# A change to a kernel

A Trainium2 kernel in raw Bass. Each change is traced through the code before it is run; then its result is given, and at the end why.

## The inputs

From the reference program:

~~~python
D_MODEL = 1024
BATCH = 1
SEQ = 512
DEPTH = 1
N_HEADS = 16
HEAD_DIM = D_MODEL // N_HEADS
N_MIXERS = 2
CHUNK = 64
LEFT_CHUNKS = 8
BAND = (LEFT_CHUNKS + 1) * CHUNK
REL_CLIP = 128
N_REL = (CHUNK - 1) + REL_CLIP + 1
Q_BLOCK = 128
D_FF = int(math.ceil(D_MODEL * 8 / 3 / 256) * 256)
N_A_LAYERS = (DEPTH + N_MIXERS - 1) // N_MIXERS
RMS_EPS = 1e-6
N_BRANCH = 4
BRANCH_WIDTH = 512
EPS = 1e-6
GM_GROUPS = 4
GM_CHUNK = 128
GM_GROUP_DIM = BRANCH_WIDTH // GM_GROUPS
DSA_HEADS = 4
DSA_HEAD_DIM = BRANCH_WIDTH // DSA_HEADS
DSA_LATENT = 128
IDX_HEADS = 4
IDX_DIM = 64
TOPK_MAX = 256
CONV_WIDTH = 3
FOX_HEADS = 4
FOX_HEAD_DIM = BRANCH_WIDTH // FOX_HEADS
W = BRANCH_WIDTH
IN_SPLITS = (
    W, W, W,
    W, DSA_LATENT, IDX_HEADS * IDX_DIM, IDX_DIM, IDX_HEADS, W,
    W, W, W, W,
    W, W, W, FOX_HEADS, W,
    N_BRANCH * D_MODEL,
)
IN_WIDTH = sum(IN_SPLITS)
_drawn_inputs = setup_inputs
def setup_inputs(seed=0):
    out = dict(first_inputs(seed))
    for name, value in second_inputs(seed + 1).items():
        if name != "x":
            out[name + "_2"] = value
    return out
def setup_inputs(seed=0):
    import zlib
    import numpy as np
    out = dict(_drawn_inputs(seed))
    spreads = {}
    factors = {'g_post_mix': 3.314,
     'g_pre_ffn': 3.199,
     'g_post_ffn': 4.819,
     'norm_g_2': 4.023,
     'gm_ln_g_2': 28.183,
     'gm_ln_b_2': 64.0,
     'gm_b_s_2': 6.193,
     'dsa_kv_g_2': 22.882,
     'dsa_w_uk_2': 4.159,
     'fox_b_f_2': 50.424}
    for name, (base, spread) in spreads.items():
        noise = np.random.default_rng([zlib.crc32(name.encode()), seed]).standard_normal(out[name].shape)
        drawn = base * np.exp(spread * noise) if base else spread * noise
        out[name] = __import__('jax').numpy.asarray(drawn.astype(out[name].dtype))
    for name, factor in factors.items():
        out[name] = (out[name] * factor).astype(out[name].dtype)
    return out
~~~

## The kernel

This version passes the check below. Parts that the changes do not touch are left out, as marked.

~~~python
from contextlib import ExitStack
import numpy as np
import concourse.bass as bass
from concourse import mybir
F32 = mybir.dt.float32
F32R = mybir.dt.float32r
ACT = mybir.ActivationFunctionType
ALU = mybir.AluOpType
AX_X = mybir.AxisListType.X
P = 128
S = 512
TT = S // P
D = 1024
KD = D // P
# ... lines 15 to 21 stand in the diff
QUADS = 2
QK2 = GU[0] // 2
ST = S // 2
W = 512
KW = W // P
# ... lines 27 to 31 left out
NEG = -1e30
# ... lines 33 to 35 left out
RING = 2
PARTS = 4
# ... lines 38 to 49 left out
QK_HEADS = P // HD
WHOLE, SUM_1, SUM_2, PLAIN_22, SUM_3, PLAIN_21, SUM_4 = range(7)
# ... lines 52 to 58 stand in the diff
    def add(name, blocks, uses):
        nonlocal n, e, open_blocks
# ... lines 61 to 108 left out
FIRST, USE, DONE = plan()
N_OPERANDS = len(DONE)
def places():
    slot, loads, at, ordinary, count = {}, {}, {}, 0, [0] * 4
# ... lines 113 to 116 left out
        loads[b] = count[where]
# ... lines 118 to 133 left out
    split_at, last = {}, {}
    for b in range(N_OPERANDS):
        split_at[b] = RING if b == FIRST["a_v"][0] else (b - (b > FIRST["a_v"][0])) % RING
        last[b] = max((o for o in range(b) if split_at[o] == split_at[b]), default=None)
    return slot, loads, at, split_at, last
SLOT, LOADS, STREAM_AT, SPLIT_AT, BEFORE = places()
N_BLOCKS = len(STREAM_AT)
UNITS = [("mha", h, t) for h in range(HEADS) for t in range(TT)]
UNITS += [("fox", h, t) for h in range(BH) for t in range(TT)]
UNITS += [("dsa", h, t) for h in range(BH) for t in range(TT)]
U_FOX = HEADS * TT
U_DSA = U_FOX + BH * TT
# ... lines 146 to 162 left out
def build(nc, dram, out):
    ctx = ExitStack()
    with ctx:
        def sb(name, shape, dt=F32):
            return ctx.enter_context(nc.sbuf_tensor(name, shape, dt))
        def sem(name):
            return ctx.enter_context(nc.semaphore(name))
# ... lines 170 to 172 left out
        xT_hi = sb("xT_hi", [P, KD, S], F32R)
        xT_lo = sb("xT_lo", [P, KD, S], F32R)
# ... lines 175 to 180 left out
        act_lo = sb("act_lo", [P, 3 * KW, S], F32R)
# ... lines 182 to 192 left out
        negmax = sb("negmax", [P, 4])
        psums = sb("psums", [P, 4])
# ... lines 195 to 202 left out
        def view(at, *shape):
            n = int(np.prod(shape))
            v = arena[:, at:at + n]
            if len(shape) == 2:
                v = v.rearrange("p (a b) -> p a b", b=shape[1])
            if len(shape) == 3:
                v = v.rearrange("p (a b c) -> p a b c", b=shape[1], c=shape[2])
            return v
        SOFT = 9992
# ... lines 212 to 222 stand in the diff
        xn = view(4096, 2, D)
        junk = view(6144, D)
        sg = view(7168, 2, S)
# ... lines 226 to 272 left out
        pair = (slice(0, HD), slice(HD, P))
        mT_hi, mT_lo = act_hi[:, KW:3 * KW, :], act_lo[:, KW:3 * KW, :]
        bank = [ctx.enter_context(nc.psum_tensor(f"bank{i}", [P, S], F32)) for i in range(4)]
        sc = [ctx.enter_context(nc.psum_tensor(f"sc{i}", [P, S], F32)) for i in range(2)]
        tp = ctx.enter_context(nc.psum_tensor("tp", [P, S], F32))
        ob = ctx.enter_context(nc.psum_tensor("ob", [P, S], F32))
# ... lines 279 to 283 left out
        w_half = [sem(f"w_half{i}") for i in range(RING)]
        first_gain = sem("first_gain")
        w_rounded, w_split, w_used = sem("w_rounded"), sem("w_split"), sem("w_used")
        bank_full = sem("bank_full")
        bank_free = [sem(f"bank_free{i}") for i in range(4)]
        x_tile = [sem(f"x_tile{t}") for t in range(TT)]
        gains_loaded, gpost_loaded, const_loaded = sem("gains_loaded"), sem("gpost_loaded"), sem("const_loaded")
        x2_spilled, x2_loaded, aconst_loaded, out_stored = sem("x2_spilled"), sem("x2_loaded"), sem("aconst_loaded"), sem("out_stored")
# ... lines 292 to 305 stand in the diff
        o_free, o_rounded = sem("o_free"), sem("o_rounded")
        olat_ready, ydsa_ready = sem("olat_ready"), sem("ydsa_ready")
# ... lines 308 to 324 left out
        def freed(e):
            return bank_free[e % 4], e // 4 + 1
# ... lines 327 to 336 left out
        def step(steps, n):
            for _ in range(n):
                next(steps, None)
        def step_between(steps, n, *others):
            for _ in range(n):
                next(steps, None)
                for other in others:
                    next(other, None)
# ... lines 345 to 359 left out
        O_FOX = HEADS // 2
# ... lines 361 to 363 left out
        def _(sp):
            def load(b):
                where = SLOT[b]
                if b >= RING:
                    before = max(o for o in range(b) if SLOT[o] == where)
                    for f in range(QUADS):
                        if before == FIRST[f"quad{f}"] + PLAIN_22:
                            sp.wait_ge(w_summed, 4 * f + 3)
                    sp.wait_ge(w_split, PARTS * (before + 1))
                sp.dma_start(w_raw[where], stream[STREAM_AT[b], :, :]).then_inc(w_loaded[where], 16)
            def loads(b, end):
                for o in range(b, end):
                    load(o)
# ... lines 377 to 395 left out
            sp.dma_start(g_first[:, :], dram["g_first"].partition_broadcast(P)).then_inc(first_gain, 16)
# ... lines 397 to 399 left out
            sp.dma_start(x_sb[:, 3, :], x_tok[:, 3, :]).then_inc(x_tile[3], 16)
            sp.dma_start(g_post[:, :], dram["g_post_mix"].partition_broadcast(P)).then_inc(gpost_loaded, 16)
# ... lines 402 to 408 stand in the diff
                loads(FIRST[f"gu{f}"], FIRST[f"quad{f}"])
                load_quad(f)
            loads(FIRST["gu2"], FIRST["gu2"] + 2)
            sp.wait_ge(lhs_split, len(LHS) * QK2 * QUADS)
            sp.dma_start(g_post[:, :], dram["g_post_ffn"].partition_broadcast(P)).then_inc(gpost_loaded, 16)
            sp.dma_start(g_first[:, :], dram["norm_g"].partition_broadcast(P)).then_inc(gains_loaded, 16)
# ... lines 415 to 418 left out
            sp.dma_start(g_post[:, 0:W], dram["ln_g"].partition_broadcast(P)).then_inc(gpost_loaded, 16)
            sp.dma_start(g_post[:, W:2 * W], dram["ln_b"].partition_broadcast(P)).then_inc(gpost_loaded, 16)
# ... lines 421 to 446 left out
        def _(pool):
# ... lines 448 to 456 left out
            def reciprocal_roots(*names):
                for n, (name, _) in enumerate(NORMS):
# ... lines 459 to 473 stand in the diff
            nc.gpsimd.memset(tri, 1.0).then_inc(tri_made, 1)
            pool.wait_ge(tri_made, 1)
# ... lines 476 to 488 left out
        def _(act):
            def split_parts(b):
                if b >= N_OPERANDS:
                    return
                if b >= RING:
                    if b in LOADS:
                        act.wait_ge(w_loaded[SLOT[b]], 16 * LOADS[b])
                    for f in range(QUADS):
                        if b - FIRST[f"quad{f}"] in (SUM_1, SUM_2, SUM_3, SUM_4):
                            act.wait_ge(w_summed, 4 * f + 1 + (SUM_1, SUM_2, SUM_3, SUM_4).index(b - FIRST[f"quad{f}"]))
                    if BEFORE[b] is not None:
                        block_done(act, BEFORE[b])
                    else:
                        act.wait_ge(folded, 8 * (QUADS + 1))
                for i in range(PARTS):
                    if b < RING and i in (0, PARTS // 2):
                        act.wait_ge(w_loaded[b] if i else w_half[b], 16)
                    cols = part_columns(i)
                    nc.scalar.activation(w_hi[SPLIT_AT[b]][:, cols], w_raw[SLOT[b]][:, cols], ACT.Copy).then_inc(w_rounded, 1)
                    yield
            def split(b):
                step(split_parts(b), PARTS)
            def read_out(dst, e, func=ACT.Copy):
                act.wait_ge(bank_full, e + 1)
                nc.scalar.activation(dst, bank[e % 4][:, :], func).then_inc(bank_free[e % 4], 1)
# ... lines 514 to 525 left out
            def norms(r, squares_b, early, late=None):
# ... lines 527 to 559 left out
                    squares_x(3)
# ... lines 561 to 606 stand in the diff
            parts = split_parts(0)
# ... lines 608 to 624 left out
            for h in range(2):
                b = FIRST[f"v{h}"]
# ... lines 627 to 670 stand in the diff
            split(FIRST["wo0"] + 3)
            def squares_wo1(t):
                act.wait_ge(bank_full, USE["wo1"] + t + 1)
                sum_squares("post1b", t, bank[(USE["wo1"] + t) % 4][:, :])
            norms(1, squares_wo1, FIRST["wo1"] + 2, FIRST["wo1"] + 3)
            def round_lhs(f, p, *names):
                for name in names:
                    if name in sums:
                        act.wait_ge(x_summed, 4 * (QK2 * f + p) + 1 + ("s3", "s1", "s2", "s4").index(name))
                    nc.scalar.activation(lhs_hi[name][:, p, :], lhs_raw[name], ACT.Copy).then_inc(lhs_rounded, 1)
# ... lines 681 to 918 left out
        def _(dve):
            def split_parts(b):
                if b >= N_OPERANDS:
                    return
                for i in range(PARTS):
                    dve.wait_ge(w_rounded, PARTS * b + i + 1)
                    cols = part_columns(i)
                    nc.vector.tensor_tensor(w_lo[SPLIT_AT[b]][:, cols], w_raw[SLOT[b]][:, cols], w_hi[SPLIT_AT[b]][:, cols].bitcast(F32),
                                            ALU.subtract).then_inc(w_split, 1)
                    yield
            def split(b):
                step(split_parts(b), PARTS)
# ... lines 931 to 969 left out
            def norms(r, src, add_b, gain_b, early, late=None):
# ... lines 971 to 1002 left out
                else:
# ... lines 1004 to 1030 left out
                    split_xT(pre, 2)
                    scale(3)
# ... lines 1033 to 1040 stand in the diff
                        s = s_ring[:, i % 4, 0:nk]
                        if kind == "fox":
# ... lines 1043 to 1070 stand in the diff
                        dve.wait_ge(p_ready, u + 1)
                        nc.vector.reciprocal(rinv[:, u % 4:u % 4 + 1], psums[:, u % 4:u % 4 + 1]).then_inc(rinv_ready, 1)
                        dve.wait_ge(rinv_ready, u + 1)
                        nc.vector.tensor_scalar(s_ring[:, u % 4, 0:nk], s_ring[:, u % 4, 0:nk], rinv[:, u % 4:u % 4 + 1], None,
                                                ALU.mult).then_inc(pn_ready, 1)
                    if o_done_early and lo <= i - 5 < hi:
                        o_done_early(i - 5)
                    yield
# ... lines 1079 to 1100 left out
            def pair_out(u):
                if u % (2 * TT) == 2 * TT - 1:
                    hp = u // (2 * TT)
# ... lines 1104 to 1136 stand in the diff
                dve.wait_ge(sumsq_done, SCOL["post1" + "ab"[h], t] + 1)
# ... lines 1138 to 1145 stand in the diff
            split(FIRST["wo0"] + 3)
            norms(1, m_sb, lambda t: None, lambda t: gain_wo(1, t), FIRST["wo1"] + 2, FIRST["wo1"] + 3)
            def add_down(h, t):
                e = USE[f"down{h}"] + t
                dve.wait_ge(folded, 8 + 16)
                dve.wait_ge(bank_full, e + 1)
                part = m_sb[:, t, W * h:W * h + W]
                nc.vector.tensor_tensor(part, part, bank[e % 4][:, :], ALU.add).then_inc(bank_free[e % 4], 1)
            def gain_down(h, t):
                dve.wait_ge(gpost_loaded, 32)
                dve.wait_ge(*freed(USE[f"down{h}"] + t))
# ... lines 1157 to 1526 left out
        def _(pe):
# ... lines 1528 to 1537 left out
            def feature_chunk(b, e, c, kc, rhs_hi, rhs_lo, tok=slice(0, S), full=True, steps=None, at=(), arriving=False):
                for k in range(kc):
# ... lines 1540 to 1544 left out
                    if full and k == kc - 1:
                        last.then_inc(bank_full, 1)
                    if k in at:
                        step(steps, 1)
            def feature_major(b, e, chunks, kc, rhs_hi, rhs_lo, steps=None, at=((),) * 4):
                for c in range(chunks):
                    open_bank(e + c)
                    feature_chunk(b, e + c, c, kc, rhs_hi, rhs_lo, steps=steps, at=at[c], arriving=c == 0)
# ... lines 1553 to 1565 stand in the diff
                        w = slice(at, at + wid)
                        tok = slice(P * t, P * t + P)
                        last = product(bank[(e + t) % 4][:, 0:wid], lhs_hi[:, k0 + k, tok], lhs_lo[:, k0 + k, tok], w_hi[SPLIT_AT[b]][:, w],
                                       w_lo[SPLIT_AT[b]][:, w], k0 + k == 0, k0 + k == total - 1)
                        if k == kc - 1 and i == len(counts) - 1:
                            last.then_inc(bank_full, 1)
                        if k == kc - 1 and i < len(counts) - 1 and t == TT - 1:
                            last.then_inc(w_used, 1)
                        if after:
                            after(i, t, k)
# ... lines 1576 to 1584 left out
            def tiles_ready(name, t):
                pe.wait_ge(xT_split, 2 * (TT * pre_use[name] + t))
# ... lines 1587 to 1591 left out
            def first_products():
# ... lines 1593 to 1606 left out
                def rest_of_w(i, t):
                    for k in range(KW):
                        if t == 0:
                            pe.wait_ge(w_split, PARTS * i + k + 1)
                        tok = slice(P * t, P * t + P)
# ... lines 1612 to 1638 left out
                for i in (0, 1):
# ... lines 1640 to 1646 stand in the diff
                    if i < hi:
                        kind, h, t = UNITS[i]
                        score_parts, _ = operands(h, t)
                        if i >= 2:
                            if UNITS[i - 2][0] == "fox":
                                pe.wait_ge(sc_free, i - 2 - U_FOX + 1)
                            else:
                                pe.wait_ge(s_ready, i - 1)
                        for n, (q, k) in enumerate(score_parts):
                            last = nc.tensor.matmul(sc[i % 2][:, 0:P * (t + 1)], q, k, start=n == 0, stop=n == len(score_parts) - 1)
                        last.then_inc(sc_ready, 1)
                    if lo <= i - 3 < hi:
                        u = i - 3
                        t = UNITS[u][2]
                        pe.wait_ge(pn_ready, u + 1)
                        if u >= 1:
                            pe.wait_ge(pT_ready, u)
# ... lines 1664 to 1680 stand in the diff
            def keep_warm(n):
                for _ in range(n):
                    nc.tensor.matmul(bank[3][:, 0:P], ident[:, :], ident[:, :], start=True, stop=True)
# ... lines 1684 to 1686 left out
            transpose_tile("pre0", 1, (0,))
            first_products()
# ... lines 1689 to 1719 stand in the diff
                for t in (2, 3):
                    transpose_tile("pre1", t)
                    yield
            last_tiles = last_transposes()
            for half in range(2):
                tok = slice(S // 2 * half, S // 2 * half + S // 2)
                for i in range(2):
# ... lines 1727 to 1732 left out
                    for c in range(2):
                        if half == 0:
                            open_bank(e + c)
                        at = ((), (((6,), (4,))[c]))[i] if half == 0 else ()
                        feature_chunk(b, e + c, c, KD, xT_hi, xT_lo, tok, full=half == 1, steps=last_tiles, at=at,
                                      arriving=half == 0 and c == 0)
            def quad(f):
                b = FIRST[f"quad{f}"]
                last_uses = USE[f"gu{f + 1}"] - 4
                for i, name in enumerate(LHS):
                    o, where = b + i, QUAD_BANK[i]
                    opens = where not in QUAD_BANK[:i]
                    for r in range(2):
# ... lines 1746 to 1749 left out
                        for k in range(QK2):
                            if r == 0:
                                pe.wait_ge(w_split, PARTS * o + k + 1)
                                pe.wait_ge(lhs_split, lhs_at(f, k if name == "a11" else QK2 - 1, name))
                            tok = slice(P * r, P * r + P)
# ... lines 1755 to 1757 left out
            for f in range(QUADS + 1):
                for i in range(0 if f else 2, GU[f]):
# ... lines 1760 to 1773 stand in the diff
            def small_products():
# ... lines 1775 to 1799 left out
                for t in range(1, TT):
                    for h in range(IDX_H):
                        n = PREP_IDX + IDX_H * (t - 1) + h
                        pe.wait_ge(prep_free, n - 1)
                        tok, keys = slice(P * t, P * t + P), slice(0, P * (t + 1))
# ... lines 1805 to 1846 left out
            fox = attention(U_FOX, U_DSA, fox_operands, TT, lambda g: pe.wait_ge(o_free, O_FOX + g), lambda g: None)
# ... lines 1848 to 1856 left out
            def dsa_finish(g):
                pe.wait_ge(olat_ready, g + 1)
                nc.tensor.matmul(ob[:, :], wuv[:, g, :], olat, start=True, stop=True).then_inc(ydsa_ready, 1)
# ... lines 1860 to 1866 left out
            pe.wait_ge(prep_free, N_PREP)
# ... lines 1868 to 1874 stand in the diff
            token_major(FIRST["out1"], USE["out1"], (4, 4), W, mT_hi, mT_lo, order=[(i, t) for i in range(2) for t in range(TT - 1)])
            tok = slice(P * (TT - 1), P * TT)
            for part in range(2):
                e = USE["out1"] + TT - 1 + part
                open_bank(e)
                for k in range(KD):
                    b, at = FIRST["out1"] + k // KW, W * (k % KW) + W // 2 * part
# ... lines 1882 to 1884 left out
                last.then_inc(bank_full, 1)
def pack_rows(w, rows, cols):
    part = w[rows][:, cols].reshape(-1, P, len(cols)).transpose(1, 0, 2)
    chunks = max(part.shape[1], KD // 2)
    out = np.zeros((P, chunks, BLK // chunks), w.dtype)
    out[:, :part.shape[1], :len(cols)] = part
    return out.reshape(P, BLK)
def weight_stream(a):
    blocks = []
    r = lambda *x: np.concatenate([np.arange(*p) for p in x])
    w_qkv, w_in = a["w_qkv"][0], a["w_in_2"][0]
    every = np.arange(D)
    def token_blocks(w, rows, cols, step=4):
        for k in range(0, len(rows), step * P):
            blocks.append(pack_rows(w, rows[k:k + step * P], cols))
# ... lines 1900 to 1906 stand in the diff
    w_down, at = a["w_down"][0], 0
    for f, count in enumerate(GU):
        for i in range(at, at + count):
# ... lines 1910 to 1939 left out
    for br in ORDER:
        n = BRANCH[br]
        for half in range(2):
            for i in range(2):
                at = col["gates"][0] + D * n + W * half + 256 * i
# ... lines 1945 to 1948 left out
    assert len(blocks) == N_BLOCKS, (len(blocks), N_BLOCKS)
    return np.stack(blocks)
def kernel(**inputs):
# ... lines 1952 to 1958 stand in the diff
        "bias": a["rel_bias"][0][:, clip],
# ... lines 1960 to 1971 left out
    feeds, dram = {}, {}
    for name, v in arrays.items():
        v = np.ascontiguousarray(v)
        feeds[f"in_{name}"] = v
        dram[name] = nc.dram_tensor(f"in_{name}", v.shape, mybir.dt.from_np(v.dtype), kind="ExternalInput").ap()
# ... lines 1977 to 1980 left out
~~~

## The check

Each version is built for the chip and then run in the instruction-level simulator with its race detector on. The run must end, and the outputs must be finite and agree with the reference within bounds. A version can fail by a data race, a semaphore race, a deadlock, NaN or inf, wrong values, a read of memory that it has not written, or a refusal by the build. The simulator fills memory that was never written with NaN and refuses most reads of bytes that still belong to an earlier tile.

## Change 1, to the kernel above

~~~diff
--- before.py
+++ after.py
@@ -15,7 +15,7 @@
 HEADS, HD = 16, 64
 CHUNK = 64
 REL_CLIP = 128
-BIAS_W = 2 * P
+BIAS_W = S
 FF = 2816
 FC = FF // P
 GU = (8, 8, 6)
@@ -52,7 +52,8 @@
 LHS = ("a11", "s1", "s2", "s4", "s3", "a12", "a22")
 LHS_STEP = {"a11": 0, "s3": 1, "s1": 2, "s2": 3, "s4": 4, "a12": 5, "a22": 6}
 QUAD_BANK = (0, 2, 1, 2, 1, 0, 1)
-MHA_AT, MHA_FIRST_AT, PAIR_AT, ONE_AT = (2, 4, 6, 7), (3, 5, 7), (0, 4), (0,)
+MHA_AT, MHA_FIRST_AT, PAIR_AT, ONE_AT = (1, 3, 5, 7), (3, 5, 7), (0, 4), (0,)
+TAIL_AT = (0, 2, 3, 5, 6, 8, 10, 11, 13, 14), (0, 2, 4, 5, 7, 8)
 SMALL_AT = (((0, 1, 3, 4, 6), (0, 3, 5, 7)), ((0, 3, 6), (0, 4)), ((0, 4), (0, 4)), ((), ()))
 def plan():
     first, use, done, n, e, open_blocks = {}, {}, [], 0, 0, 0
@@ -212,11 +213,11 @@
         q_st = [act_hi[:, KD + 2 * i:KD + 2 * i + 2, :] for i in range(2)]
         k_st = [act_lo[:, KD + 2 * i:KD + 2 * i + 2, :] for i in range(2)]
         k_lo = [[part[:, KD - 2 + i, :] for part in (act_hi, act_lo)] for i in range(2)]
-        v_wide = view(0, TT, HEADS * P)
-        v_place = [v_wide[:, t, :].rearrange("p (a w) -> p a w", w=2 * P) for t in range(TT)]
-        biases = view(8192, 4, BIAS_W)
+        v = view(0, TT, HEADS * HD)
+        biases = [view(at, BIAS_W) for at in (SOFT + 4 * S, SOFT + 5 * S, SOFT + 6 * S, 9088)]
         s_ring = view(SOFT, 4, S)
         pT = view(SOFT + 4 * S, 3, S)
+        head_pT_at = [4096 + 1664 * i for i in range(3)]
         oT_hi, oT_lo = act_hi[:, 0:KD, :], act_lo[:, 0:KD, :]
         m_sb = view(0, TT, D)
         m_gained = view(9216, TT, D)
@@ -292,14 +293,14 @@
         latent_loaded = sem("latent_loaded")
         cum_stored, cum_loaded = sem("cum_stored"), sem("cum_loaded")
         qi_rounded, ki_rounded = sem("qi_rounded"), sem("ki_rounded")
-        v_zeroed = sem("v_zeroed")
         masks_made, ident_made, tri_made = sem("masks_made"), sem("ident_made"), sem("tri_made")
         sumsq_done, var_begun, var_done, rstd_done = sem("sumsq_done"), sem("var_begun"), sem("var_done"), sem("rstd_done")
         gained, x_updated, xn_done = sem("gained"), sem("x_updated"), sem("xn_done")
         xpose_done, xT_rounded, xT_split = sem("xpose_done"), sem("xT_rounded"), sem("xT_split")
         bias_loaded = [sem(f"bias_loaded{i}") for i in range(4)]
         bias_ready = sem("bias_ready")
-        q_rounded, k_rounded, first_split = sem("q_rounded"), sem("k_rounded"), sem("first_split")
+        q_rounded, k_rounded, first_split, k_split = sem("q_rounded"), sem("k_rounded"), sem("first_split"), sem("k_split")
+        k_doubled = [sem(f"k_doubled{c}") for c in range(QK_HEADS)]
         sc_ready, sc_free, part_done, s_ready = sem("sc_ready"), sem("sc_free"), sem("part_done"), sem("s_ready")
         max_ready, p_ready, rinv_ready, pn_ready = sem("max_ready"), sem("p_ready"), sem("rinv_ready"), sem("pn_ready")
         tp_ready, pT_ready, pv_done = sem("tp_ready"), sem("pT_ready"), sem("pv_done")
@@ -402,7 +403,17 @@
             sp.dma_start(kvg[:, :], dram["kvg"].partition_broadcast(P)).then_inc(const_loaded, 16)
             sp.dma_start(bf[:, :], dram["bf"].partition_broadcast(P)).then_inc(const_loaded, 16)
             sp.dma_start(convw[:, :, :], dram["convw"]).then_inc(const_loaded, 16)
-            loads(RING, FIRST["gu0"])
+            loads(RING, FIRST["qk0"] + 3)
+            for i in range(HEADS // QK_HEADS):
+                for c in range(QK_HEADS):
+                    if c:
+                        sp.wait_ge(*freed(USE[f"qk{i}"]))
+                    else:
+                        sp.wait_ge(k_split, i + 1)
+                    for k in (k_st[i % 2][:, c, :], k_lo[i % 2][c]):
+                        sp.dma_start(k[pair[1 - c], :], k[pair[c], :]).then_inc(k_doubled[c], 16)
+                load(FIRST[f"qk{i}"] + 3)
+            loads(FIRST["wo0"] + 3, FIRST["gu0"])
             sp.wait_ge(xn_done, 2 * TT)
             sp.dma_start(g_first[:, :], dram["g_pre_ffn"].partition_broadcast(P)).then_inc(gains_loaded, 16)
             for f in range(QUADS):
@@ -459,15 +470,10 @@
                     if name in names:
                         pool.wait_ge(var_done, n + 1)
                         nc.gpsimd.tensor_tensor(rstd[:, n:n + 1], var[:, n:n + 1], minus_half[:, :], ALU.pow).then_inc(rstd_done, 1)
-            for t in (0, 1):
-                nc.gpsimd.memset(v_wide[:, t, :], 0.0).then_inc(v_zeroed, 1)
             reciprocal_roots("pre0")
-            pool.wait_ge(xpose_done, 2 * TT)
-            for t in (2, 3):
-                nc.gpsimd.memset(v_wide[:, t, :], 0.0).then_inc(v_zeroed, 1)
             for h in range(HEADS):
                 pool.wait_ge(bias_loaded[h % 4], 16 * (h // 4 + 1))
-                nc.gpsimd.memset(biases[0:CHUNK, h % 4, BIAS_W - CHUNK:BIAS_W], NEG).then_inc(bias_ready, 1)
+                nc.gpsimd.memset(biases[h % 4][0:CHUNK, BIAS_W - CHUNK:BIAS_W], NEG).then_inc(bias_ready, 1)
             reciprocal_roots("post1", "pre1")
             reciprocal_roots("post2", "pre2")
             pool.wait_ge(x_updated, 2 * TT)
@@ -561,46 +567,49 @@
                 round_xT(name, 3)
             def attention(lo, hi, o_done):
                 for i in range(lo, hi + 7):
-                    if lo <= i - 6 < hi:
-                        o_done(i - 6)
+                    u = i - 7 if lo < U_FOX else i - 6
+                    if lo <= u < hi:
+                        o_done(u)
                     if i < hi:
                         kind, h, t = UNITS[i]
                         nk = P * (t + 1)
                         if kind == "mha" and t == 0:
                             bias_load(h + 2)
-                        if kind == "fox" or (kind == "mha" and t >= 2):
+                        if kind == "fox":
                             act.wait_ge(sc_ready, i + 1)
-                            if i >= 4:
-                                act.wait_ge(tp_ready, i - 3)
-                        if kind == "mha" and t >= 2:
-                            act.wait_ge(bias_ready, h + 1)
-                            nc.scalar.activation(s_ring[:, i % 4, 0:nk - BIAS_W], sc[i % 2][:, 0:nk - BIAS_W], ACT.Identity,
-                                                 bias=biases[:, h % 4, 0:1], scale=HD ** -0.5).then_inc(part_done, 1)
-                        if kind == "fox":
+                            act.wait_ge(tp_ready, i - 3)
                             nc.scalar.activation(s_ring[:, i % 4, 0:nk], sc[i % 2][:, 0:nk], ACT.Identity,
                                                  bias=cumq[:, t, h:h + 1], scale=BD ** -0.5).then_inc(sc_free, 1)
                     if lo <= i - 1 < hi:
                         u = i - 1
                         nk = P * (UNITS[u][2] + 1)
-                        act.wait_ge(max_ready, u + 1)
+                        if u < U_FOX:
+                            act.wait_ge(s_ready, u + 1)
+                        else:
+                            act.wait_ge(max_ready, u - U_FOX + 1)
                         if u >= 4:
                             act.wait_ge(rinv_ready, u - 3)
                         nc.scalar.activation(s_ring[:, u % 4, 0:nk], s_ring[:, u % 4, 0:nk], ACT.Exp, bias=negmax[:, u % 4:u % 4 + 1],
-                                             accum_out=psums[:, u % 4:u % 4 + 1]).then_inc(p_ready, 1)
+                                             scale=-1.0 if u < U_FOX else 1.0, accum_out=psums[:, u % 4:u % 4 + 1]).then_inc(p_ready, 1)
                     if lo <= i - 3 < hi:
                         u = i - 3
-                        nk = P * (UNITS[u][2] + 1)
+                        kind, h, t = UNITS[u]
+                        nk = P * (t + 1)
                         act.wait_ge(tp_ready, u + 1)
-                        if u >= 3:
+                        if kind == "mha":
+                            if h >= 3:
+                                act.wait_ge(pv_done, 2 * TT * ((h - 3) // 2 + 1))
+                            nc.scalar.activation(view(head_pT_at[h % 3] + P * t, t + 1, 3 * P)[:, :, 0:P], tp[:, 0:nk].rearrange("p (j s) -> p j s", s=P),
+                                                 ACT.Copy).then_inc(pT_ready, 1)
+                        else:
                             act.wait_ge(pv_done, u - 2)
-                        nc.scalar.activation(pT[:, u % 3, 0:nk], tp[:, 0:nk], ACT.Copy).then_inc(pT_ready, 1)
+                            nc.scalar.activation(pT[:, u % 3, 0:nk], tp[:, 0:nk], ACT.Copy).then_inc(pT_ready, 1)
                     yield
             def bias_load(h):
                 if h < HEADS:
                     if h >= 4:
                         act.wait_ge(s_ready, TT * (h - 3))
-                        act.wait_ge(part_done, 2 * (h - 3))
-                    act.dma_start(biases[:, h % 4, :], dram["bias"][h, :, :]).then_inc(bias_loaded[h % 4], 16)
+                    act.dma_start(biases[h % 4], dram["bias"][h, :, :]).then_inc(bias_loaded[h % 4], 16)
             def first_squares(t):
                 act.wait_ge(x_tile[t], 16)
                 sum_squares("pre0", t, x_sb[:, t, :])
@@ -627,44 +636,40 @@
                 split(b + 2)
                 for t in range(TT):
                     e = USE[f"v{h}"] + t
-                    act.wait_ge(v_zeroed, TT)
-                    act.wait_ge(bank_full, e + 1)
-                    for c in range(QK_HEADS):
-                        last = nc.scalar.activation(v_place[t][:, 4 * h:4 * h + 4, (P + HD) * c:(P + HD) * c + HD],
-                                                    bank[e % 4][:, :].rearrange("p (a w) -> p a w", w=P)[:, :, HD * c:HD * c + HD], ACT.Copy)
-                    last.then_inc(bank_free[e % 4], 1)
+                    read_out(v[:, t, W * h:W * h + W], e)
                 split(b + 3)
             def pair_out(u):
                 if u % (2 * TT) == 2 * TT - 1:
                     act.wait_ge(pv_done, u + 1)
                     nc.scalar.activation(oT_hi[:, u // (2 * TT), :], ob[:, :], ACT.Copy).then_inc(o_rounded, 1)
             def queries_out(i):
+                e = USE[f"qk{i}"] + 1
+                for c in range(2):
+                    act.wait_ge(bank_full, e + 1)
+                    nc.scalar.activation(q_st[i % 2][pair[c], c, :], bank[e % 4][pair[c], :], ACT.Copy, scale=HD ** -0.5).then_inc(q_rounded, 1)
+                    yield
+            def keys_out(i):
                 e = USE[f"qk{i}"]
                 for c in range(2):
                     act.wait_ge(bank_full, e + 1)
-                    nc.scalar.activation(q_st[i % 2][pair[c], c, :], bank[e % 4][pair[c], :], ACT.Copy).then_inc(q_rounded, 1)
-                    yield
-            def keys_out(i):
-                e = USE[f"qk{i}"] + 1
-                for c in range(2):
-                    act.wait_ge(bank_full, e + 1)
-                    for place in range(2):
-                        nc.scalar.activation(k_st[i % 2][pair[place], c, :], bank[e % 4][pair[c], :], ACT.Copy).then_inc(k_rounded, 1)
+                    nc.scalar.activation(k_st[i % 2][pair[c], c, :], bank[e % 4][pair[c], :], ACT.Copy).then_inc(k_rounded, 1)
                     yield
             mha = attention(0, U_FOX, pair_out)
+            step(keys_out(0), 2)
             step(queries_out(0), 2)
-            step(keys_out(0), 2)
-            keys, parts = iter(()), split_parts(FIRST["qk0"] + 2)
+            queries, parts = iter(()), split_parts(FIRST["qk0"] + 2)
             for i in range(1, HEADS // QK_HEADS):
+                step(queries, 1)
+                step_between(mha, len(MHA_FIRST_AT if i == 1 else MHA_AT), queries, parts)
+                keys = keys_out(i)
                 step(keys, 1)
-                step_between(mha, len(MHA_FIRST_AT if i == 1 else MHA_AT), keys, parts)
-                queries = queries_out(i)
-                step(queries, 1)
-                step_between(mha, len(MHA_AT), queries, parts)
-                keys, parts = keys_out(i), split_parts(FIRST[f"qk{i}"] + 2)
-            step(keys, 1)
-            step_between(mha, 4 * TT, keys, parts)
-            split(FIRST["wo0"] + 2)
+                step_between(mha, len(MHA_AT), keys, parts)
+                queries, parts = queries_out(i), split_parts(FIRST[f"qk{i}"] + 2)
+            step(queries, 1)
+            step_between(mha, len(TAIL_AT[0]), queries, parts)
+            parts = split_parts(FIRST["wo0"] + 2)
+            step_between(mha, len(TAIL_AT[1]), parts)
+            step(parts, PARTS)
             for t in range(TT):
                 act.wait_ge(bank_full, USE["wo0"] + t + 1)
                 sum_squares("post1a", t, bank[(USE["wo0"] + t) % 4][:, :])
@@ -1033,8 +1038,9 @@
                 split_xT(pre, 3)
             def attention(lo, hi, o_done, o_done_early=None):
                 for i in range(lo, hi + 7):
-                    if o_done and lo <= i - 6 < hi:
-                        o_done(i - 6)
+                    u = i - 7 if lo < U_FOX else i - 6
+                    if o_done and lo <= u < hi:
+                        o_done(u)
                     if i < hi:
                         kind, h, t = UNITS[i]
                         nk = P * (t + 1)
@@ -1043,28 +1049,27 @@
                             dve.wait_ge(sc_free, i - U_FOX + 1)
                             dve.wait_ge(cum_loaded, 16)
                             nc.vector.tensor_tensor(s, s, negcumk[:, h, 0:nk], ALU.add).then_inc(part_done, 1)
-                            dve.wait_ge(part_done, HEADS * 2 + i - U_FOX + 1)
+                            dve.wait_ge(part_done, i - U_FOX + 1)
                             nc.vector.tensor_tensor(s[:, nk - P:nk], s[:, nk - P:nk], cmask[:, :], ALU.add).then_inc(s_ready, 1)
                         else:
                             dve.wait_ge(sc_ready, i + 1)
                             if i >= 4:
                                 dve.wait_ge(tp_ready, i - 3)
                         if kind == "mha":
-                            w = min(nk, BIAS_W)
                             dve.wait_ge(bias_ready, h + 1)
-                            if t >= 2:
-                                dve.wait_ge(part_done, 2 * h + t - 1)
-                            nc.vector.scalar_tensor_tensor(out=s[:, nk - w:nk], in0=sc[i % 2][:, nk - w:nk], scalar=HD ** -0.5,
-                                                           in1=biases[:, h % 4, BIAS_W - w:BIAS_W], op0=ALU.mult,
-                                                           op1=ALU.add).then_inc(s_ready, 1)
+                            if i >= 4:
+                                dve.wait_ge(p_ready, i - 3)
+                            nc.vector.tensor_tensor_reduce(out=s, in0=sc[i % 2][:, 0:nk], in1=biases[h % 4][:, BIAS_W - nk:BIAS_W], scale=-1.0,
+                                                           scalar=-NEG, op0=ALU.add, op1=ALU.min,
+                                                           accum_out=negmax[:, i % 4:i % 4 + 1]).then_inc(s_ready, 1)
                         if kind == "dsa":
                             nc.vector.scalar_tensor_tensor(out=s, in0=sc[i % 2][:, 0:nk], scalar=BD ** -0.5,
                                                            in1=cmask[:, :] if t == 0 else sel[t], op0=ALU.mult,
                                                            op1=ALU.add).then_inc(s_ready, 1)
-                        dve.wait_ge(s_ready, i + 1)
-                        if i >= 4:
+                        if kind != "mha":
+                            dve.wait_ge(s_ready, i + 1)
                             dve.wait_ge(p_ready, i - 3)
-                        nc.vector.reduce_max(negmax[:, i % 4:i % 4 + 1], s, AX_X, negate=True).then_inc(max_ready, 1)
+                            nc.vector.reduce_max(negmax[:, i % 4:i % 4 + 1], s, AX_X, negate=True).then_inc(max_ready, 1)
                     if lo <= i - 1 < hi:
                         u = i - 1
                         nk = P * (UNITS[u][2] + 1)
@@ -1104,33 +1109,32 @@
                     dve.wait_ge(o_rounded, hp + 1)
                     nc.vector.tensor_tensor(oT_lo[:, hp, :], ob[:, :], oT_hi[:, hp, :].bitcast(F32), ALU.subtract).then_inc(o_free, 1)
             def queries_split(i):
-                e, q = USE[f"qk{i}"], q_st[i % 2]
+                e, q = USE[f"qk{i}"] + 1, q_st[i % 2]
                 for c in range(2):
                     dve.wait_ge(q_rounded, 2 * i + c + 1)
-                    nc.vector.tensor_tensor(q[pair[1 - c], c, :], bank[e % 4][pair[c], :], q[pair[c], c, :].bitcast(F32), ALU.subtract)\
+                    nc.vector.scalar_tensor_tensor(out=q[pair[1 - c], c, :], in0=bank[e % 4][pair[c], :], scalar=HD ** -0.5,
+                                                   in1=q[pair[c], c, :].bitcast(F32), op0=ALU.mult, op1=ALU.subtract)\
                         .then_inc(bank_free[e % 4] if c else first_split, 1)
                     yield
             def keys_split(i):
-                e, k = USE[f"qk{i}"] + 1, k_st[i % 2]
+                e, k = USE[f"qk{i}"], k_st[i % 2]
                 for c in range(2):
-                    dve.wait_ge(k_rounded, 4 * i + 2 * c + 2)
-                    for place in range(2):
-                        last = nc.vector.tensor_tensor(k_lo[i % 2][c][pair[place], :], bank[e % 4][pair[c], :], k[pair[c], c, :].bitcast(F32),
-                                                       ALU.subtract)
-                    last.then_inc(bank_free[e % 4] if c else first_split, 1)
+                    dve.wait_ge(k_rounded, 2 * i + c + 1)
+                    nc.vector.tensor_tensor(k_lo[i % 2][c][pair[c], :], bank[e % 4][pair[c], :], k[pair[c], c, :].bitcast(F32), ALU.subtract)\
+                        .then_inc(bank_free[e % 4] if c else k_split, 1)
                     yield
             mha = attention(0, U_FOX, pair_out)
+            step(keys_split(0), 2)
             step(queries_split(0), 2)
-            step(keys_split(0), 2)
-            keys, parts = iter(()), split_parts(FIRST["qk0"] + 2)
+            queries, parts = iter(()), split_parts(FIRST["qk0"] + 2)
             for i in range(1, HEADS // QK_HEADS):
+                step(queries, 1)
+                step_between(mha, len(MHA_FIRST_AT if i == 1 else MHA_AT), queries, parts)
+                keys = keys_split(i)
                 step(keys, 1)
-                step_between(mha, len(MHA_FIRST_AT if i == 1 else MHA_AT), keys, parts)
-                queries = queries_split(i)
-                step(queries, 1)
-                step_between(mha, len(MHA_AT), queries, parts)
-                keys, parts = keys_split(i), split_parts(FIRST[f"qk{i}"] + 2)
-            step(keys, 1)
+                step_between(mha, len(MHA_AT), keys, parts)
+                queries, parts = queries_split(i), split_parts(FIRST[f"qk{i}"] + 2)
+            step(queries, 1)
             def gain_wo(h, t):
                 e = USE[f"wo{h}"] + t
                 dve.wait_ge(gpost_loaded, 16)
@@ -1138,8 +1142,10 @@
                 part = slice(W * h, W * h + W)
                 nc.vector.tensor_tensor(m_sb[:, t, part], bank[e % 4][:, :], g_post[:, part], ALU.mult).then_inc(bank_free[e % 4], 1)
                 dve.wait_ge(*freed(e))
-            step_between(mha, 4 * TT, keys, parts)
-            split(FIRST["wo0"] + 2)
+            step_between(mha, len(TAIL_AT[0]), queries, parts)
+            parts = split_parts(FIRST["wo0"] + 2)
+            step_between(mha, len(TAIL_AT[1]), parts)
+            step(parts, PARTS)
             for t in range(TT):
                 begin_variance("post1", t)
                 gain_wo(0, t)
@@ -1553,13 +1559,14 @@
             def token_major(first, e, counts, wid, lhs_hi, lhs_lo, before=None, after=None, order=None):
                 blocks = first if isinstance(first, tuple) else tuple(range(first, first + len(counts)))
                 total = sum(counts)
-                for i, t in order or [(i, t) for i in range(len(counts)) for t in range(TT)]:
+                for i, t, *some in order or [(i, t) for i in range(len(counts)) for t in range(TT)]:
                     b, kc, k0 = blocks[i], counts[i], sum(counts[:i])
+                    ks = some[0] if some else range(kc)
                     if i == 0:
                         open_bank(e + t)
                     if before:
-                        before(i, t)
-                    for k in range(kc):
+                        before(i, t, ks)
+                    for k in ks:
                         if t == 0:
                             pe.wait_ge(w_split, PARTS * b + (k + 1 if kc <= PARTS else PARTS))
                         at = BLK // max(kc, KD // 2) * k
@@ -1640,7 +1647,7 @@
                     high(i, 3)
                     rest_of_x(i, 3)
                     rest_of_w(i, 3)
-            def attention(lo, hi, operands, group, begin, finish, joined=False):
+            def attention(lo, hi, operands, group, begin, finish, joined=None):
                 for i in range(lo, hi + 7):
                     if lo <= i - 6 < hi and (i - 6 - lo) % group == group - 1:
                         finish((i - 6 - lo) // group)
@@ -1664,17 +1671,20 @@
                         for j in range(t + 1):
                             last = nc.tensor.transpose(tp[:, P * j:P * j + P], s_ring[:, u % 4, P * j:P * j + P], ident[:, :])
                         last.then_inc(tp_ready, 1)
-                    if lo <= i - 5 < hi:
+                    if joined and lo <= i - 5 < hi and (i - 5 - lo) % group == group - 1:
+                        pe.wait_ge(pT_ready, i - 4)
+                        joined((i - 5 - lo) // group, (0,))
+                    if joined and lo <= i - 6 < hi and (i - 6 - lo) % group == group - 1:
+                        joined((i - 6 - lo) // group, range(1, TT)).then_inc(pv_done, group)
+                    if not joined and lo <= i - 5 < hi:
                         u = i - 5
                         _, h, t = UNITS[u]
                         _, (vals, dst) = operands(h, t)
                         pe.wait_ge(pT_ready, u + 1)
-                        place = (u - lo) % group
-                        if place == 0:
+                        if (u - lo) % group == 0:
                             begin((u - lo) // group)
                         for j in range(t + 1):
-                            last = nc.tensor.matmul(dst, vals(j), pT[:, u % 3, P * j:P * j + P], start=j == 0 and (place == 0 or not joined),
-                                                    stop=j == t and (place == group - 1 or not joined))
+                            last = nc.tensor.matmul(dst, vals(j), pT[:, u % 3, P * j:P * j + P], start=j == 0, stop=j == t)
                         last.then_inc(pv_done, 1)
                     yield
             pe.wait_ge(ident_made, 2)
@@ -1689,31 +1699,38 @@
             token_major(FIRST["v1"], USE["v1"], (4, 4), W, xT_hi, xT_lo)
             def mha_operands(h, t):
                 i, c = h // QK_HEADS, h % QK_HEADS
+                if t == 0:
+                    pe.wait_ge(k_doubled[c], 32 * (i + 1))
                 if t == 0 and c == 0:
-                    pe.wait_ge(first_split, 2 * i + 2)
+                    pe.wait_ge(first_split, i + 1)
                 if t == 0 and c == 1:
-                    pe.wait_ge(*freed(USE[f"qk{i}"]))
                     pe.wait_ge(*freed(USE[f"qk{i}"] + 1))
                 tok, keys = slice(P * t, P * t + P), slice(0, P * (t + 1))
-                return (((q_st[i % 2][:, c, tok], k_st[i % 2][:, c, keys]), (q_st[i % 2][:, c, tok], k_lo[i % 2][c][:, keys])),
-                        (lambda j: v_wide[:, j, P * h:P * h + P], ob[:, tok]))
-            def mha_begin(g):
-                if g == 0:
+                return ((q_st[i % 2][:, c, tok], k_st[i % 2][:, c, keys]), (q_st[i % 2][:, c, tok], k_lo[i % 2][c][:, keys])), None
+            def mha_values(g, key_tiles):
+                if key_tiles[0] == 0 and g == 0:
                     for e in range(USE["v0"], USE["qk0"]):
                         pe.wait_ge(*freed(e))
-                else:
+                if key_tiles[0] == 0 and g:
                     pe.wait_ge(o_free, g)
-            mha = attention(0, U_FOX, mha_operands, 2 * TT, mha_begin, lambda g: None, joined=True)
+                for j in key_tiles:
+                    for c in range(QK_HEADS):
+                        h = QK_HEADS * g + c
+                        at = head_pT_at[h % 3] + S * j
+                        last = nc.tensor.matmul(ob[pair[c], P * j:S], v[:, j, HD * h:HD * h + HD], view(at, S - P * j), start=j == 0, stop=j == TT - 1)
+                return last
+            mha = attention(0, U_FOX, mha_operands, 2 * TT, None, lambda g: None, joined=mha_values)
             for i in range(HEADS // QK_HEADS):
                 at = (((), ()), (MHA_FIRST_AT, MHA_AT), (MHA_AT, MHA_AT))[min(i, 2)]
                 feature_major(FIRST[f"qk{i}"], USE[f"qk{i}"], 2, KD, xT_hi, xT_lo, mha, at)
-            def heads_ready(i, t):
+            def heads_ready(i, t, ks):
                 if t == 0:
-                    pe.wait_ge(o_free, HEADS // 4 * (i + 1))
+                    pe.wait_ge(o_free, HEADS // 4 * i + ks[-1] + 1)
             def last_heads(i, t, k):
-                if i == 0:
+                if KW * t + k in TAIL_AT[0] if i == 0 else 3 * t + k in TAIL_AT[1] and k < 3:
                     step(mha, 1)
-            token_major(FIRST["wo0"], USE["wo0"], (4, 4), W, oT_hi, oT_lo, heads_ready, last_heads)
+            token_major(FIRST["wo0"], USE["wo0"], (4, 4), W, oT_hi, oT_lo, heads_ready, last_heads,
+                        [(0, t, range(KW)) for t in range(TT)] + [(1, t, range(3)) for t in range(TT)] + [(1, t, (3,)) for t in range(TT)])
             token_major(FIRST["wo1"], USE["wo1"], (4, 4), W, oT_hi, oT_lo, after=transposes_at("pre1", {(0, 2, 3): 0, (1, 2, 2): 1}),
                         order=((0, 0), (1, 0), (0, 1), (1, 1), (0, 2), (0, 3), (1, 2), (1, 3)))
             def last_transposes():
@@ -1760,14 +1777,14 @@
                     feature_major(FIRST[f"gu{f}"] + i, USE[f"gu{f}"] + 2 * i, 2, KD, xT_hi, xT_lo)
                 if f < QUADS:
                     quad(f)
-            def gated_ready(i, t):
+            def gated_ready(i, t, ks):
                 if t == 0:
                     pe.wait_ge(act_split, 3 * (i + 1))
             token_major(FIRST["down0"], USE["down0"], (3, 3), W, act_hi, act_lo, gated_ready)
             token_major(FIRST["down1"], USE["down1"], (3, 3), W, act_hi, act_lo,
                         after=transposes_at("pre2", {(1, 2, 2): 0, (1, 3, 2): 1}),
                         order=((0, 0), (0, 1), (1, 0), (1, 1), (0, 2), (0, 3), (1, 2), (1, 3)))
-            token_major(FIRST["a_v"], USE["a_v"], (4, 4), W, xT_hi, xT_lo, lambda i, t: tiles_ready("pre2", t + 1) if i == 0 else None,
+            token_major(FIRST["a_v"], USE["a_v"], (4, 4), W, xT_hi, xT_lo, lambda i, t, ks: tiles_ready("pre2", t + 1) if i == 0 else None,
                         transposes_at("pre2", {(1, 1, 0): 2, (0, 2, 2): 3}), ((0, 0), (0, 1), (1, 0), (1, 1), (0, 2), (1, 2), (0, 3), (1, 3)))
             token_major(FIRST["cwf"], USE["cwf"], (KD,), P + IDX_D + IDX_H + BH, xT_hi, xT_lo)
             feature_major(FIRST["qi"], USE["qi"], 2, KD, xT_hi, xT_lo)
@@ -1868,7 +1885,7 @@
             dsa = attention(U_DSA, N_UNITS, dsa_operands, TT, lambda g: pe.wait_ge(o_free, O_DSA + g), dsa_finish)
             for br in ORDER:
                 gates(br)
-            def merged_ready(i, t):
+            def merged_ready(i, t, ks):
                 if t == 0:
                     pe.wait_ge(merged_split, 4 * (i + 1))
             token_major(FIRST["out0"], USE["out0"], (4, 4), W, mT_hi, mT_lo, merged_ready)
@@ -1900,7 +1917,7 @@
     for h in range(2):
         token_blocks(w_qkv, every, r((2 * D + W * h, 2 * D + W * h + W)))
     for i in range(HEADS // QK_HEADS):
-        blocks.append(pack_rows(w_qkv, every, r((P * i, P * i + P), (D + P * i, D + P * i + P))))
+        blocks.append(pack_rows(w_qkv, every, r((D + P * i, D + P * i + P), (P * i, P * i + P))))
     for h in range(2):
         token_blocks(a["w_o"][0], every, r((W * h, W * h + W)))
     gu = np.stack([a["w_gate"][0].reshape(D, FC, P), a["w_up"][0].reshape(D, FC, P)], 2).reshape(D, 2 * FF)
@@ -1952,7 +1969,7 @@
     import concourse.bacc as bacc
     from concourse.bass_utils import run_bass_kernel_spmd
     a = {k: np.asarray(v) for k, v in inputs.items()}
-    clip = np.clip(P + np.arange(P)[:, None] - np.arange(BIAS_W)[None, :], 1 - CHUNK, REL_CLIP) + CHUNK - 1
+    clip = np.clip(BIAS_W - P + np.arange(P)[:, None] - np.arange(BIAS_W)[None, :], 1 - CHUNK, REL_CLIP) + CHUNK - 1
     arrays = {
         "weights": weight_stream(a),
         "x": a["x"][0],
~~~

### Trace

1. Hunks in order.
- BIAS_W goes 256 to 512; MHA_AT changes; TAIL_AT is new.
- `v_wide` becomes `v` at 0..4096. Biases move to 12040, 12552, 13064 and 9088. Head pT buffers start at 4096, 5760 and 7424.
- `v_zeroed` goes; `k_split` and `k_doubled[0..1]` arrive.
- SP doubles keys by DMA and interleaves the weight loads.
- Pool loses its memsets of `v_wide`.
- ACT: no partial bias, Exp with scale -1, pT scatter, plain v readout, queries scaled, keys copied once, new tail.
- DVE: `tensor_tensor_reduce`, swapped splits, tail.
- PE: `ks` in token_major, joined values, `pv_done` by 8, operand waits, wo0 order.
- Host: key/query columns swapped, clip widened.

2. Does the arena overlap? v ends at 4096 and the pT slots end at 5760, 7424 and 9088. Bias 3 is 9088..9600, s_ring 9992..12040, and biases 0-2 run to 13576. The `pT` of fox shares biases 0-2, but its first write follows tp_ready 65, behind every MHA s_ready. xn (4096..6144) was read by earlier PE transposes, and tp_ready orders the ACT write after them. junk (6144..7168) is written for post1a only after bank_full of wo0, behind all values on PE. Other residents of the arena in left-out lines cannot be judged.

3. pT layout. The writer puts key tile j of query tile t at at + 128t + 384j. The reader starts at at + 512j and reaches tile t at 512j + 128(t-j), the same number. The last block ends at 384 + 1152 + 128 = 1664, the slot size. Every element read is written: j=1 reads 512..896, from t=1,2,3.

4. Bias values. Column 512 - nk + k gives 384 + p - 512 + 128(t+1) - k = 128t + p - k, the true distance. The memset masks rows 0..63 of the last 64 columns. The reduce writes -(sc + bias) and takes the minimum from 1e30, so negmax = -max. Exp with scale -1 gives exp(s - max). The query scale 1/8 is a power of two, applied to both hi and lo. Only one tensor input is in PSUM, which VectorE allows.

5. Counts after MHA. part_done now starts at zero, and fox waits i - 64 + 1. max_ready also starts at fox, and ACT waits u - 64 + 1. s_ready still counts all units. bias_load(h) waits TT*(h-3), the last read by head h-4. negmax slot reuse waits p_ready i-3, which is Exp of unit i-4.

6. Values on PE. Group 0: step 12 waits pT_ready 8 and runs j=0; step 13 runs j=1..3 and adds 8 to pv_done. ACT's pair_out(7) runs at step 14. Head 3 reuses slot 0 and waits for 8; head 5 reuses head 2's slot and waits for 16, given at step 21 while its own write is at step 23. Head 15 waits for 56, group 6. No cycle. The two heads write partitions 0..63 and 64..127 of ob, different quadrants, so each start clears only its own bits; j=0 writes all 512 columns. The Trainium skill lists compute semaphores as incremented by 1; whether the builder refuses 8 is not shown, a small risk.

7. Tail counts. Steps are 7 + 6*8 = 55, then 10 + 6 = 16, total 71 = U_FOX + 7. PE has 10 hits in 16 positions for block 0, and 6 for block 1 with k < 3. heads_ready asks for o_free 4, 7 and 8. After 65 steps DVE has done pair 6 (step 62), and after 71 pair 7 (step 70). bank_full fires only on k=3 of block 1. Bank opening: t=3 needs the qk7 queries freed, which DVE does after step 55; PE gives step 55 at t=0, k=0. Closed.

8. Weight loads on SP. Iteration i loads qk{i+3}; ACT splits qk{i+1} in loop i, loaded by SP iteration i-2. The last iteration loads wo0+2, and the following range begins at wo0+3. No gap.

9. Query and key handling. The host puts keys in chunk 0 and queries in chunk 1, and `e` follows in both engines. DVE frees the key bank at c=1, after both halves. k_st is refilled by i+2 after both heads of i were scored. SP waits k_split for c=0 and `freed` for c=1, so the DMA sources are complete.

10. Do the completion counts of k_doubled separate different pairs? Each (i, c) adds two DMAs of 16. PE waits `pe.wait_ge(k_doubled[c], 32 * (i + 1))` at t == 0. SP never waits on k_doubled. For c=0: keys(1) c=0 is split by DVE after step 2, and DVE step 0 needs sc_ready 1, behind PE's wait for 32. Ordered. At i=2 keys c=0 follow step 10, and PE's wait for 64 is at unit 8. Ordered.

11. For c=1: PE waits for k_doubled[1] ≥ 32 at unit 4. DVE does `step(keys, 1)` after units 0..2, then step_between runs unit 3 followed by keys c=1. That frees bank USE["qk1"], and SP issues the two i=1, c=1 DMAs on k_doubled[1]. Needed from PE: bank_full of chunk 0 (k=7), and scores of unit 3 and tp_ready 1 (both chunk 1, k=1). ACT likewise copies c=1 after its step 3. PE's unit 4 comes at chunk 1, k=3, and nothing in that chain needs it.

12. Middle trip: keys(2) c=1 follows unit 11, while PE waits for 64 at unit 12. ACT step 11 reaches back only to tp_ready 9, from PE step 11. Again one unit too early. The last trip, keys(7), follows unit 51 against the wait at unit 52.

13. Does the SP queue close it? The Trainium skill's DMA page says two DMAs in flight sharing one semaphore can satisfy a wait before the earlier has landed, and completion is not FIFO per issuing engine. SP's load between them waits on weight splits, not on k_doubled. So the wait for 32 at unit 4 can be met partly by i=1's increments; the read of the doubled half of k_st[0] then lacks an ordering. In likely timing the older DMAs landed long before, so values would stay right; only an ordering check sees it.

14. Weighing. Arithmetic, layout, counts and progress all close. The remaining fault is the unordered increments on k_doubled[1], which recur for every i. A semaphore race is the expected first report. The doubt is whether the detector credits the queue's order; the increment by 8 is a lesser risk.

Verdict before the run: it fails with a semaphore race (chance of passing: 45 in 100).

### Result

The version was refused by the build.

~~~text
ValueError: only gpsimd can initiate dmas that cast (dtypes that differ, or float32r to float32r), but attempted to cast in_=AP(tensor=SBTensorHandle(name='act_lo', shape=VecI64([128, 12, 512]), dtype=dt.float32r, base_partition=0, manual_sbuf_range=None, manual_base_name=None, donated_from=None), offset=4096, ap=[[6144, 64], [1, 512]], const_val=None, runtime_checks=(), dep_tracking_offset=None) to out=AP(tensor=SBTensorHandle(name='act_lo', shape=VecI64([128, 12, 512]), dtype=dt.float32r, base_partition=0, manual_sbuf_range=None, manual_base_name=None, donated_from=None), offset=397312, ap=[[6144, 64], [1, 512]], const_val=None, runtime_checks=(), dep_tracking_offset=None)
  line 1995, in kernel: build(nc, dram, out)
  line 364, in build: @block.sync
  line 414, in _: sp.dma_start(k[pair[1 - c], :], k[pair[c], :]).then_inc(k_doubled[c], 16)
~~~

## Trying a fix

The message refuses the SP copy `k[pair[1 - c], :]` from `k[pair[c], :]`: both ends are `act_lo` in float32r, and only gpsimd may issue float32r to float32r, counted as a cast. Offset 4096 is row 8, `k_st[0]` head 0; 397312 is 64 * 6144 + 4096, its other half. Change 1 added this doubling. `k_lo` goes through the same line. The halves need a plain byte copy, so F32 views of both ends keep the queue and the rounded bits. Behind it stands the race of steps 11 and 12, recounted: DVE frees bank `USE["qk1"]` after attention step 3, so SP may add to `k_doubled[1]` before PE waits for 32 at unit 4. SP must first see the earlier pair's full 32 * i, which orders the new increments after the counted ones.

~~~diff
--- before.py
+++ after.py
@@ -411,6 +411,8 @@
                     else:
                         sp.wait_ge(k_split, i + 1)
+                    if i:
+                        sp.wait_ge(k_doubled[c], 32 * i)
                     for k in (k_st[i % 2][:, c, :], k_lo[i % 2][c]):
-                        sp.dma_start(k[pair[1 - c], :], k[pair[c], :]).then_inc(k_doubled[c], 16)
+                        sp.dma_start(k[pair[1 - c], :].bitcast(F32), k[pair[c], :].bitcast(F32)).then_inc(k_doubled[c], 16)
                 load(FIRST[f"qk{i}"] + 3)
             loads(FIRST["wo0"] + 3, FIRST["gu0"])
~~~

Both ends become F32, so SP issues a plain copy and the already rounded bits arrive unchanged. The added wait counts only SP's own earlier copies, two of 16 per pair and head, so it cannot close a cycle. PE's targets stay the same. Left open: the build may object to a float32r matmul operand written through an F32 view, and it has not yet reached `tensor_tensor_reduce` or the increment of `pv_done` by 8. These weigh moderately. Chance of passing: 66 in 100.

The patched version passed the check.

The run confirms that the F32 views clear the refusal; the patched version was not run on a chip. It cures the fault. No run tested the added `k_doubled` wait alone, so the race it addresses is not proven by a run. By step 10 the wait adds no order at c = 0: `k_split` already follows PE's wait for the earlier count there. At c = 1 it holds the next pair's copies, and SP's weight loads after them, until the earlier copies have landed. The accepted build also settles the open points on `tensor_tensor_reduce` and the increment by 8.

## Why change 1 failed

The deciding rule is on the DMA page of the Trainium skill: a cast during a DMA is for GpSimd's queue only, and a float32r source is read as float32, so a float32r destination always casts. Before the change no DMA made the second halves. ACT wrote both halves of `k_st` and DVE both halves of `k_lo`, so the rule was never met there.

On a chip. The build refuses this version, so no program exists and nothing reaches a chip.

The trace in hindsight. Step 9 fell short: what it says of the frees and the sources stands, but it treated the doubling as a question of complete sources and never set the operands' dtype against the queue that issues them. `act_lo = sb("act_lo", [P, 3 * KW, S], F32R)` and the DMA line are both printed. The DVE splits of the same kernel write `.bitcast(F32)` where they read a rounded tensor, as in `k[pair[c], c, :].bitcast(F32)`.

Steps 10 to 13 describe a second suspicion, shared counts on `k_doubled[1]`. It holds by the code: the later increments are ordered neither after PE's wait nor after the increments which that wait counted. No run shows it, since the build stopped first and the patched version makes SP wait for the earlier pair.

Step 14 ranked that race first, although a build refusal comes before any simulated ordering. The increment by 8, left open in step 6, stands in the patched version and was accepted.

To carry over. When a change adds a DMA, read the dtype of both operands against the issuing queue. Dtypes that differ are a cast, and so is any float32r destination; only gpsimd may start a cast. Float32 views of both sides, as in the patch, make it a plain copy.
